# A change to a kernel

A Trainium2 kernel in Tile. Each change is traced through the code before it is run; then its result is given, and at the end why.

## The reference

~~~python
import numpy as np
def setup_inputs():
    batch, n_heads, seq_t, seq_s, channels = 8, 12, 512, 512, 64
    return {
        "x": np.random.randn(batch, n_heads, seq_t, channels).astype(np.float32),
        "y": np.random.randn(batch, n_heads, seq_s, channels).astype(np.float32),
    }
def reference(x: np.ndarray, y: np.ndarray) -> np.ndarray:
    return np.einsum('bhtc,bhsc->bhts', x, y).astype(np.float32)
import numpy as _np_drawn
_drawn = setup_inputs
def setup_inputs():
    _np_drawn.random.seed(105514959)
    return _drawn()
~~~

## The kernel

This version passes the check below.

~~~python
from contextlib import ExitStack
import concourse.bass as bass
import concourse.tile as tile
from concourse import bass_utils, mybir
from concourse._compat import with_exitstack
@with_exitstack
def kernel_body(
    ctx: ExitStack,
    tc: tile.TileContext,
    x: bass.AP,
    y: bass.AP,
    out: bass.AP,
):
    nc = tc.nc
    B, H, T, C = x.shape
    _, _, S, _ = y.shape
    P = 128
    G = 16
    Q = P // G
    R = T // Q
    NG = B * H // G
    NH = 2 * NG
    V = G // 4
    K = 8
    E = R // K
    D = 32
    SLOTS = 5
    N = K * S
    SINGLE = 2 * V - 2
    ALONE = [2, 3, 4, 5]
    SHARED = V * NH - V
    PAIRS = 4
    LATE = 10
    ROUND = [1, 2, 0]
    ROUNDS = [ROUND[n % 3] for n in range(LATE)]
    while len(ROUNDS) < (V * NH - SINGLE) // 2:
        ROUNDS += [PAIRS - 1, *ROUND[LATE % 3:], *ROUND[:LATE % 3]]
    LAST = 2 * ROUNDS[(V * NH - SINGLE) // 2 - 1]
    CUT = [S, 3 * S]
    LEFT = 2 * S
    fp32 = mybir.dt.float32
    bf16 = mybir.dt.bfloat16
    u32 = mybir.dt.uint32
    COPY = mybir.ActivationFunctionType.Copy
    assert C == 2 * D and S == T and R == 2 * D and Q * V == D
    assert N == R * C and NG > 2
    xf, yf, of = (a.rearrange("b h t c -> (b h t c)") for a in (x, y, out))
    xv, yv = (a.rearrange("(g p n) -> g p n", p=P, n=N) for a in (xf, yf))
    ov = of.rearrange("(o u h q n) -> o h q u n", u=2, h=V, q=Q * E, n=N)
    ow = of.rearrange("(o a j q n) -> o j q a n", a=4, j=2, q=Q * E, n=N)
    def buffer(name, width, dtype):
        return nc.alloc_sbuf_tensor(name, [P, width], dtype)[:, :]
    room = buffer("room", 2 * PAIRS * N, fp32)
    pairs = [room[:, 2 * n * N:2 * (n + 1) * N] for n in range(PAIRS)]
    slots = [p[:, j * N:(j + 1) * N] for p in pairs for j in range(2)]
    def spare(g, lo, hi):
        return slots[SLOTS + g - 1][:, lo * N // 4:hi * N // 4]
    spares = range(1, 2 * PAIRS - SLOTS + 1)
    xks = [
        spare(g, 0, 2).bitcast(bf16) if g in spares else buffer(f"xk{g}", R * C, bf16)
        for g in range(NG - 1)
    ]
    ybs = [
        [
            spare(g, 2 + h, 3 + h).bitcast(u32) if g in spares else buffer(f"yb{h}{g}", R // 2 * D, u32)
            for g in range(NG - 1 + h)
        ]
        for h in range(2)
    ]
    xbs = [buffer(f"xb{half}", K * E * D, u32) for half in range(2)]
    xTs = [buffer(f"xT{i}", K * D * E, u32) for i in range(2)]
    yTs = [buffer(f"yT{i}", D * R // 2, u32) for i in range(2)]
    pms = [nc.alloc_psum_tensor(f"pm{i}", [P, 4, S], fp32)[:, :, :] for i in range(2)]
    turns = [(0, 5), (5, 3), (8, 8)]
    engines = {"act": nc.scalar, "dve": nc.vector, "pool": nc.gpsimd, "pe": nc.tensor, "sp": nc.sync}
    sems, ticks, snaps, writer, readers = {}, {}, {}, {}, {}
    known, own = {e: {} for e in engines}, {e: {} for e in engines}
    def need(name, points, told=True):
        best = {}
        for p, v in points:
            if known[name].get(p, 0) < v:
                best[p] = max(best.get(p, 0), v)
        for p, v in list(best.items()):
            if any(snaps[q, w].get(p, 0) >= v for q, w in best.items() if q != p):
                del best[p]
        for p, v in best.items():
            if told:
                engines[name].wait_ge(sems[p], v)
            known[name][p] = v
            for q, w in snaps[p, v].items():
                known[name][q] = max(known[name].get(q, 0), w)
    def promise(name, reads, writes):
        points = [writer[r] for r in (*reads, *writes) if r in writer]
        points += [v for w in writes for v in readers.get(w, ())]
        if name == "pool" and name in ticks:
            points.append((name, ticks[name]))
        return points
    def record(name, p, step, reads, writes, queue=False):
        at = (p, ticks.get(p, 0) + step)
        ticks[p] = at[1]
        if not queue:
            own[name][p] = at[1]
        snaps[at] = {**known[name], **own[name], p: at[1]}
        for r in reads:
            readers.setdefault(r, []).append(at)
        for w in writes:
            writer[w], readers[w] = at, []
    def signal(p):
        if p not in sems:
            sems[p] = nc.alloc_semaphore(p)
        return sems[p]
    def emit(name, make, reads=(), writes=(), dma=None, by=None, step=1):
        need(name, promise(name, reads, writes))
        p = by or name
        if dma is not None:
            p, step = f"dma{dma}", 16
        made = make().then_inc(signal(p), step)
        record(name, p, step, reads, writes, dma is not None)
        return made.ins.name
    late = [f"dma{LAST}", "dmapool"]
    for p in late:
        signal(p)
    loaded = {}
    places = [0, 4, 3, 1, 2, 0, 4, 3, 1, 2, 4, 3]
    first = [0, 1, 2, 4, 0, 1]
    heads = [0, 2, 1, 3]
    held = {
        SLOTS + g - 1: [[("xk", g)], [("yb", h, g, ch) for h in range(2) for ch in range(2)]]
        for g in spares
    }
    in_front = ["dve", "pool", "dve", "act"]
    def copy(name, dst, src, reads, writes, by=None):
        emit(
            name,
            lambda: nc.scalar.activation(dst, src, COPY)
            if name == "act"
            else engines[name].tensor_copy(dst, src),
            reads,
            writes,
            by=by,
        )
    def both(*ids):
        return [("slot", i, pm) for i in ids for pm in range(2)]
    def place(ap, pattern):
        name = ap.tensor.name
        return mybir.PhysicalAccessPattern(
            ap=pattern, offset=ap.offset, dtype=ap.dtype, memref=name, memsetref=f"{name}_set"
        )
    def transfer(name, dst, src, to=None, of=None):
        to = to or dst.ap
        of = of or [src.ap[0], *[[1, 1]] * (len(to) - len(src.ap)), *src.ap[1:]]
        return engines[name].add_instruction(
            mybir.InstDMACopy(
                name=nc.get_next_instruction_name(),
                engine=engines[name].engine,
                ins=[place(src, of)],
                outs=[place(dst, to)],
                mode="Copy",
                cce_op=mybir.AluOpType.bypass,
                queue={"sp": "qSPDynamicHW", "pool": "qPoolDynamic"}[name],
            )
        )
    def load(n):
        i = loaded[n] = places[n]
        return emit(
            "sp",
            lambda: nc.sync.dma_start(slots[i], (yv if n % 2 else xv)[n // 2]),
            writes=both(i),
            dma=i,
        )
    def compress(n):
        i = loaded.pop(n)
        g = n // 2
        if n % 2 == 0:
            xk = g % (NG - 1)
            copy("act", xks[xk], slots[i], both(i), [("xk", xk)])
            return
        ys = slots[i].rearrange("p (r c) -> p r c", c=C)
        for half in range(2):
            b = g % (NG - 1 + half)
            yv2 = ybs[half][b].bitcast(bf16).rearrange("p (j c w) -> p j w c", j=R // 2, w=2)
            for ch in range(2):
                copy(
                    in_front[2 * half + ch] if n < 2 * NG - 1 or ch == 0 else "pool",
                    yv2[ch * 64:(ch + 1) * 64],
                    ys[half * 64:(half + 1) * 64, :, ch * D:(ch + 1) * D].rearrange(
                        "p (j w) c -> p j w c", w=2
                    ),
                    both(i),
                    [("yb", half, b, ch)],
                )
    def mix(i, name, part):
        g, half = divmod(i, 2)
        ch, u = divmod(part, 2)
        lo = half * 64 + u * D
        xk = g % (NG - 1)
        xv2 = xbs[half].bitcast(bf16).rearrange("p (k e c u) -> p k e c u", k=K, e=E, u=2)
        copy(
            name,
            xv2[part * D:(part + 1) * D, :, :, :, u],
            xks[xk].rearrange("p (e k c) -> p k e c", e=E, k=K)[lo:lo + D, :, :, ch * D:(ch + 1) * D],
            [("xk", xk)],
            [("xb", half, part)],
        )
    def transposes(i):
        g, half = divmod(i, 2)
        b = g % (NG - 1 + half)
        emit(
            "dve",
            lambda: nc.vector.transpose(
                xTs[half].rearrange("p (k r e) -> p k e r", k=K, e=E),
                xbs[half].rearrange("p (k e c) -> p k e c", k=K, e=E),
            ),
            [("xb", half, part) for part in range(4)],
            [("xT", half)],
        )
        emit(
            "dve",
            lambda: nc.vector.transpose(
                yTs[half].rearrange("p (r j) -> p j r", r=D),
                ybs[half][b].rearrange("p (j c) -> p j c", c=D),
            ),
            [("yb", half, b, ch) for ch in range(2)],
            [("yT", half)],
            by="made",
            step=V,
        )
    def products(half, h, k):
        xT = xTs[half].bitcast(bf16).rearrange("p (k h m) -> p k h m", k=K, h=V)
        yT = yTs[half].bitcast(bf16)
        for j in range(4):
            last = nc.tensor.matmul(
                pms[k // 4][:, j, :], xT[:, k + j, h, :], yT[:, h * S:(h + 1) * S],
                start=True, stop=True,
            )
        return last
    def all_products():
        with nc.Fori(1, V * NH + 1, 2 * V, engines=[nc.tensor.engine]) as first:
            for half in range(2):
                for j, h in enumerate(heads):
                    at = half * V + j
                    if j == 0:
                        nc.tensor.wait_ge(sems["made"], first + (half * V + V - 1))
                    for p in range(2):
                        nc.tensor.wait_ge(sems[f"free{p}"], first + at)
                        products(half, h, 4 * p).then_inc(signal("pe"), 1)
    def part(name, dst, src, k, reads, dma):
        assert src.ap[0][1] == 2 * k and dst.ap[0][1] == k
        emit(
            name, lambda: transfer(name, dst, src, dst.ap),
            reads=reads, dma=dma,
        )
    def shares(o, s):
        to, mine = ov[o // V, heads[o % V]], slots[s]
        def odd(name, b, e, k, lo, hi):
            p = 4 * e + 32 * b + (32 if e > 7 else 0)
            n = 2 * k
            dst = to[p // 2:p // 2 + n, 1, lo:hi].rearrange("(k i) n -> k i n", i=2)
            part(name, dst, mine[p + 1:p + 2 * n:2, lo:hi], k, both(s), "pool" if name == "pool" else s)
        for b in range(2):
            for e, k in turns:
                odd("pool", b, e, k, 0, N if e else CUT[b])
        for b in range(2):
            odd("sp", b, 0, 4, CUT[b], N - b * LEFT)
    remade = [
        (1, CUT[1], (N - LEFT - CUT[1]) // 3, 4, 13, 3, 0),
        (1, N - LEFT, LEFT, 20, 8, 5, 0),
        (0, CUT[0], (N - CUT[0]) // 8, 4, 0, 8, 0),
    ]
    def lies(e):
        return 4 * e + (32 if e > 7 else 0)
    def again():
        half, h = SHARED // V % 2, heads[SHARED % V]
        xT = xTs[half].bitcast(bf16)
        yT = yTs[half].bitcast(bf16)
        for b, first, width, n, e, k, skip in remade:
            for q in range(4 * k // n - 1, -1, -1):
                begin, end = first + q * width, first + (q + 1) * width
                cuts = sorted({begin, end, *range(begin + (S - skip) % S, end, S), *(c for c in range(0, N, S) if begin < c < end)})
                top = lies(e) + (q + 1) * n
                for lo, hi in zip(cuts, cuts[1:]):
                    stop = (lo // S * V + h) * P + 32 * b + 20
                    at = lo - begin + skip
                    assert at // S == (hi - begin + skip - 1) // S
                    last = nc.tensor.matmul(
                        pms[0][:top, at // S, at % S:at % S + hi - lo],
                        xT[:, stop - top:stop],
                        yT[:, h * S + lo % S:h * S + lo % S + hi - lo], start=True, stop=True,
                    )
        return last
    def rest():
        half = SHARED // V % 2
        to = ov[SHARED // V, heads[SHARED % V]]
        top = lies(16)
        mine = xks[0][:top].bitcast(fp32)[:, :LEFT]
        emit("pe", again, [("xT", half), ("yT", half)], [("pm", 0)])
        copy("dve", mine, pms[0][:top, :LEFT // S].rearrange("p j s -> p (j s)"), [("pm", 0)], [("xk", 0)])
        for b, first, width, n, e, k, skip in sorted(remade, key=lambda r: r[4]):
            row, pieces = 16 * b + 10 - n // 2, 4 * k // n
            dst = to[row:row + n // 2, 1, first:first + pieces * width]
            dst = dst.rearrange("i (k n) -> k i n", k=k) if n == 4 else dst.rearrange("(k i) n -> k i n", k=k)
            p = lies(e)
            part("pool", dst, mine[p + 1:p + 4 * k:2, skip:skip + width], k, [("xk", 0)], "pool")
    def store(o):
        i, j = divmod(o, V)
        if o == SHARED:
            s = 2 * ROUNDS[(o - SINGLE) // 2]
            shares(o, s)
        elif o == SHARED + 1:
            n = ROUNDS[(o - SINGLE) // 2]
            emit(
                "sp", lambda: transfer("sp", ow[i, heads[j - 1]][:, :2], pairs[n][::2]),
                reads=both(2 * n, 2 * n + 1), dma=2 * n,
            )
            emit(
                "sp", lambda: transfer("sp", ov[i, heads[j]][:, 1], slots[2 * n + 1][1::2]),
                reads=both(2 * n + 1), dma=2 * n + 1,
            )
        elif o in ALONE:
            s = first[o]
            emit("sp", lambda: nc.sync.dma_start(ov[i, heads[j]], slots[s]), reads=both(s), dma=s)
        elif o % 2:
            n = first[o] // 2 if o < SINGLE else ROUNDS[(o - SINGLE) // 2]
            emit(
                "sp", lambda: transfer("sp", ow[i, heads[j - 1]], pairs[n]),
                reads=both(2 * n, 2 * n + 1), dma=2 * n,
            )
    def result(o):
        s = first[o] if o < SINGLE else 2 * ROUNDS[(o - SINGLE) // 2] + o % 2
        ot = slots[s].rearrange("p (r s) -> p r s", s=S)
        for k in range(0, K, 4):
            pm = k // 4
            half = o // V % 2
            reads, writes = [("xT", half), ("yT", half)], [("pm", pm)]
            signal("pe")
            need("pe", promise("pe", reads, writes), told=False)
            record("pe", "pe", 1, reads, writes)
            copy(
                "dve" if o == V * NH - 1 else "act", ot[:, k:k + 4, :], pms[pm],
                [("pm", pm)], [("slot", s, pm), *(held[s][pm] if s in held else ())], by=f"free{pm}",
            )
        store(o)
    def prepare(i):
        if i < NH:
            transposes(i)
        if i + 1 < NH:
            for part in range(4):
                mix(i + 1, "dve", part)
    for n in range(SLOTS):
        tc.no_tile_sem_insts.add(load(n))
    tc.close()
    tc.compile()
    for p in range(2):
        nc.scalar.nop().then_inc(signal(f"free{p}"), 1)
        ticks[f"free{p}"] = 1
    for half, name in enumerate(("dve", "pool")):
        emit(
            name,
            lambda: engines[name].memset(xbs[half], 0.0),
            writes=[("xb", half, part) for part in range(4)],
        )
    for n in range(2 * NG):
        if n > 7:
            result(n - 8)
        compress(n)
        mix(n // 4, "pool", n % 4)
        if n == 4:
            transposes(0)
        if n < 5:
            load(n + SLOTS)
        elif n in (6, 8):
            load(n // 2 + 7)
        if n == 9:
            transposes(1)
    prepare(2)
    for o in range(V, V * NH):
        result(o)
        if o % V == V - 1:
            prepare(o // V + 2)
    all_products()
    rest()
    emit("sp", nc.sync.nop)
    for points in ([p for p in sems if p not in late], late):
        need("pool", [(p, ticks[p]) for p in points])
        numbers = [sems[p].num for p in points]
        assert max(numbers) - min(numbers) == len(points) - 1
        nc.gpsimd.sem_clear(range(min(numbers), max(numbers) + 1))
_INS = ['x', 'y']
_OUTS = [((8, 12, 512, 512), 'float32')]
def kernel(**inputs):
    import numpy as _np
    import concourse.bacc as _bacc
    import concourse.tile as _tile
    from concourse import mybir as _mybir
    from concourse.bass_utils import run_bass_kernel_spmd as _run
    nc = _bacc.Bacc("TRN2", target_bir_lowering=False, num_devices=1)
    arrays, args = {}, []
    for name in _INS:
        a = _np.ascontiguousarray(inputs[name])
        if a.dtype.kind in "iu":
            a = a.astype(_np.int64)
        arrays[f"in_{name}_dram"] = a
        args.append(nc.dram_tensor(f"in_{name}_dram", a.shape, _mybir.dt.from_np(a.dtype), kind="ExternalInput").ap())
    for i, (shape, dtype) in enumerate(_OUTS):
        dt = _mybir.dt.from_np(_np.dtype(dtype))
        args.append(nc.dram_tensor(f"out_{i}_dram", shape, dt, kind="ExternalOutput").ap())
    with _tile.TileContext(nc) as tc:
        kernel_body(tc, *args)
    r = _run(nc, [arrays], core_ids=[0])
    got = tuple(r.results[0][f"out_{i}_dram"] for i in range(len(_OUTS)))
    return got[0]
~~~

## The check

Each version is built for the chip and then run in the instruction-level simulator with its race detector on. The run must end, and the outputs must be finite and agree with the reference within bounds. A version can fail by a data race, a semaphore race, a deadlock, NaN or inf, wrong values, a read of memory that it has not written, or a refusal by the build. The simulator fills memory that was never written with NaN and refuses most reads of bytes that still belong to an earlier tile. Tile gives a tile its slot at its first write; tiles of one tag take their slots in the order in which the code first writes them, while other ready work may be reordered; a deadlock over slots is found when the kernel is built. The race detector takes semaphore waits and drains, with what follows from them, as order. Queue order serves between TensorE's matmuls and transposes, except in the row-tile case below; on another engine it does not order a compute instruction's write after an earlier compute instruction's read, whatever the distance. It also counts as data races, when nothing orders them, two engines on one PSUM bank and 32-partition quadrant, reads included; two matmuls from different row tiles of one tiling mode into one bank and quadrant; and two Pool instructions in which different Q7 cores both read or both write the same 16 partitions, the cores being counted from each operand's start partition. A wait on an engine's compute instruction covers its earlier compute instructions. Most reads of SBUF or PSUM bytes last written under another tensor's name are refused, padding included.

## Change 1, to the kernel above

~~~diff
--- before.py
+++ after.py
@@ -36,7 +36,6 @@
     while len(ROUNDS) < (V * NH - SINGLE) // 2:
         ROUNDS += [PAIRS - 1, *ROUND[LATE % 3:], *ROUND[:LATE % 3]]
     LAST = 2 * ROUNDS[(V * NH - SINGLE) // 2 - 1]
-    CUT = [S, 3 * S]
     LEFT = 2 * S
     fp32 = mybir.dt.float32
     bf16 = mybir.dt.bfloat16
@@ -71,6 +70,7 @@
     xTs = [buffer(f"xT{i}", K * D * E, u32) for i in range(2)]
     yTs = [buffer(f"yT{i}", D * R // 2, u32) for i in range(2)]
     pms = [nc.alloc_psum_tensor(f"pm{i}", [P, 4, S], fp32)[:, :, :] for i in range(2)]
+    passed = buffer("passed", 2 * 16, u32)
     turns = [(0, 5), (5, 3), (8, 8)]
     engines = {"act": nc.scalar, "dve": nc.vector, "pool": nc.gpsimd, "pe": nc.tensor, "sp": nc.sync}
     sems, ticks, snaps, writer, readers = {}, {}, {}, {}, {}
@@ -123,7 +123,7 @@
     loaded = {}
     places = [0, 4, 3, 1, 2, 0, 4, 3, 1, 2, 4, 3]
     first = [0, 1, 2, 4, 0, 1]
-    heads = [0, 2, 1, 3]
+    heads = [1, 3, 0, 2]
     held = {
         SLOTS + g - 1: [[("xk", g)], [("yb", h, g, ch) for h in range(2) for ch in range(2)]]
         for g in spares
@@ -252,20 +252,26 @@
         )
     def shares(o, s):
         to, mine = ov[o // V, heads[o % V]], slots[s]
-        def odd(name, b, e, k, lo, hi):
+        def odd(name, b, e, k, hi=N):
             p = 4 * e + 32 * b + (32 if e > 7 else 0)
             n = 2 * k
-            dst = to[p // 2:p // 2 + n, 1, lo:hi].rearrange("(k i) n -> k i n", i=2)
-            part(name, dst, mine[p + 1:p + 2 * n:2, lo:hi], k, both(s), "pool" if name == "pool" else s)
+            dst = to[p // 2:p // 2 + n, 1, :hi].rearrange("(k i) n -> k i n", i=2)
+            part(name, dst, mine[p + 1:p + 2 * n:2, :hi], k, both(s), "pool" if name == "pool" else s)
         for b in range(2):
             for e, k in turns:
-                odd("pool", b, e, k, 0, N if e else CUT[b])
+                if e:
+                    odd("pool", b, e, k)
+                else:
+                    emit(
+                        "pool", lambda: transfer("pool", passed[:2 * k, 16 * b:16 * (b + 1)], xbs[0][:2 * k, :16]),
+                        [("xb", 0, 0)], [("passed", b)], "pool",
+                    )
         for b in range(2):
-            odd("sp", b, 0, 4, CUT[b], N - b * LEFT)
+            odd("sp", b, 0, 4, N - b * LEFT)
     remade = [
-        (1, CUT[1], (N - LEFT - CUT[1]) // 3, 4, 13, 3, 0),
+        (1, 0, (N - LEFT) // 3, 4, 13, 3, 0),
         (1, N - LEFT, LEFT, 20, 8, 5, 0),
-        (0, CUT[0], (N - CUT[0]) // 8, 4, 0, 8, 0),
+        (0, 0, N // 8, 4, 0, 8, 0),
     ]
     def lies(e):
         return 4 * e + (32 if e > 7 else 0)
~~~

### Trace

1. Hunks in order.
 - `CUT` goes.
 - A 128-byte SBUF buffer `passed` (32 u32 per partition) is added.
 - `heads` becomes `[1, 3, 0, 2]`, which touches PE order, store destinations and `again()`.
 - In `shares`, `odd` loses `lo`. The two Pool transfers with `e == 0` become copies from `xbs[0]` into `passed`, and the SP transfers start at column 0.
 - `remade` starts at column 0, with new widths.

2. Space. Constants: NG = 6, NH = 12, V = 4, Q = 8, R = 64, E = 8, N = 4096.
 - `room` is 8·4096·4 = 131072 bytes per partition.
 - `xk` outside the spares (g = 0, 4) is 16384, and five `yb` buffers of 4096 are 20480.
 - `xbs` is 16384, `xTs` 16384 and `yTs` 8192.
 - The sum is 208896, and with `passed` 209024. The Trainium skill's SBUF page gives about 208 KiB usable, so about 3,800 bytes remain.

3. Does the new `heads` keep results and destinations together? PE takes `for j, h in enumerate(heads)`, and `store` uses `heads[j]` for the same j, so the single stores agree. For pairs, `ow` splits the u·4+h index as a·2+j.
 - At o = 1, `ow[0, heads[0]]` is j = 1, with a = 0..3 meaning (u0,h1), (u0,h3), (u1,h1), (u1,h3).
 - The even slot holds head 1 and the odd slot head 3, the same arrangement heads 0 and 2 had.
 - At o = 3 and 5 the stores are single (ALONE). At o = 47, `heads[2]` = 0 selects heads 0 and 2.
 - At o = 45, `ow[11, 1][:, :2]` takes the u = 0 rows of heads 1 and 3, and `ov[11, 3][:, 1]` the odd rows of head 3.
 The permutation is consistent.

4. SHARED = 44 is now head 1. Do the transfers still cover its odd rows (u = 1, 64 rows of 4096 columns)?
 - Pool, e = 5, k = 3: p = 20 and 52, rows 10–15 and 26–31.
 - Pool, e = 8, k = 8: p = 64 and 96, rows 32–47 and 48–63.
 - SP, b = 0: p = 0, `mine[1:16:2]`, rows 0–7, columns 0–4095.
 - SP, b = 1: p = 32, rows 16–23, columns 0–3071.
 - Still to come from `rest`: rows 8–9 in full, rows 24–25 to column 3072, and rows 16–25 from 3072.

5. `rest` with the new `remade`.
 - `(0, 0, 512, 4, 0, 8, 0)`: row = 0+10−2 = 8, two rows, 8·512 = 4096 columns.
 - `(1, 0, 1024, 4, 13, 3, 0)`: row = 24, two rows, 3·1024 = 3072 columns.
 - `(1, 3072, 1024, 20, 8, 5, 0)`: row = 16, ten rows, one piece of 1024.
 All are covered, with no overlap in DRAM. `part` asserts source count 2k and destination count k: `mine[1:32:2]` is 16 = 2·8, `mine[85:96:2]` is 6 = 2·3, `mine[65:84:2]` is 10 = 2·5. All hold.

6. Does `xT[:, stop - top:stop]` go below zero now that columns start at 0? With h = 1, `stop = (lo // S * 4 + 1) * 128 + 32 * b + 20`.
 - Third entry, lo = 0, q = 0: stop = 148, top = 4. At q = 7, k = 7: stop = 3732, top = 32.
 - First entry, q = 0: lo = 0, stop = 180, top = `lies(13)`+4 = 88, so the start is 92.
 - First entry, q = 2: lo = 2048, top = 96, stop = 2228.
 - Second entry: lo = 3072, stop = 3252, top = 84.
 No start is negative. With head 0, the first columns would have had stop 20 or 52, so the two hunks belong together.

7. Do the right rows land? For the third entry, PSUM rows 4q..4q+3 come from the last four columns of the slice, m = 16..19. The odd ones, 17 and 19, are output rows 8 and 9.
 - First entry: rows 84+4q.. come from m = 48..51, output rows 24 and 25.
 - Second entry: rows 64..83 come from m = 32..51, output rows 16–25.
 - Order on PE is top 96, 92, 88, then 84, then 32 down to 4. Each later write touches only rows below those already final.
 Every matmul uses `start=True` and nothing accumulates, so the flags do no harm.

8. Cuts and banks. The third entry has width 512, so each piece is one cut with `at` = 0, bank 0. First and second split at +512, `at` 0 and 512, banks 0 and 1; the assert on `at // S` holds. The copy reads `pms[0][:96, :2]`: the q = 2 matmuls of the first entry write rows 0–95 of both banks, so nothing unwritten is read. `mine` is 1024 fp32 = 4096 bytes inside the 8192 bytes of `xk0`. The moving operand is `yT[:, 512 + ...]`, head 1, whole within 512.

9. PE against other engines at `again()`: `emit("pe", again, ..., [("pm", 0)])` brings in the last reader of `pm` 0, the DVE copy at o = 47, through `free0`. That wait is new to PE, so it is issued. The DVE copy then waits on `pe`. The row tile is always the full 128 rows, so queue order serves among the matmuls.

10. The new Pool copies. `emit("pool", lambda: ..., [("xb", 0, 0)], [("passed", b)], "pool")` puts `dma` in fifth position, as the signature has it. `k` = 5, so source and destination are each 10 partitions of 16 u32, equal shapes, and the lambda runs at once.
 - Who wrote those bytes? `memset(xbs[0])` fills everything, then `mix` part 0 writes partitions 0–31 of the same tensor.
 - The last writer is `mix(10, "dve", 0)`, from `prepare(9)` after o = 31. `promise` adds that DVE tick and Pool waits on it unless it is already known; the mix had itself waited for its predecessors.
 - Does anything write `xb0` afterwards? `prepare(10)` mixes half 1, and `prepare(11)` and later mix nothing. There is no later writer.

11. Could `passed` race? b = 0 writes words 0–15 and b = 1 words 16–31; they are disjoint, and nothing reads them.

12. Semaphores. Pool still issues six transfers in `shares`, then three in `rest`; `dmapool` counts 16 each. Is any intermediate value waited on? Later writers of slot 44's buffer, `xb0` or the same words of `passed` would need one, but results 46 and 47 use another pair, no mix remains and the two copies write disjoint words of `passed`. Only the final total is waited on before `sem_clear`, and `ticks` follows the actual emits. Allocation order of the `late` semaphores is untouched, so the contiguity assert holds.

13. Slot order: the first slot read on Pool is now the e = 5 transfer, and it carries `both(s)`, so it waits on both `free` counts. The SP reads carry it too.

14. Weighing: no fault was found. The riskiest new access is the DMA read of `xbs[0]`, closed by `[("xb", 0, 0)]` in the reads; next is the stationary slice near column 0, closed by h = 1 in `stop`. The forecast is a pass, the remaining doubt being the space margin and the builder's view of the small copy.

Verdict before the run: it passes the check (chance of passing: 88 in 100).

### Result

The version passed the check.

## Why change 1 passed

A near version failed with a semaphore race:

~~~text
SemaphoreRace: Pool (I-552) waits for semaphore $101 dmapool >= 16, which can be met by Pool (I-547) (incremented it to 16) and also by Pool (I-550) (incremented it to 48): on hardware the wait may pass after either.
~~~

From that version to this one:

~~~diff
--- before.py
+++ after.py
@@ -71,5 +71,5 @@
     yTs = [buffer(f"yT{i}", D * R // 2, u32) for i in range(2)]
     pms = [nc.alloc_psum_tensor(f"pm{i}", [P, 4, S], fp32)[:, :, :] for i in range(2)]
-    passed = buffer("passed", 16, u32)
+    passed = buffer("passed", 2 * 16, u32)
     turns = [(0, 5), (5, 3), (8, 8)]
     engines = {"act": nc.scalar, "dve": nc.vector, "pool": nc.gpsimd, "pe": nc.tensor, "sp": nc.sync}
@@ -264,6 +264,6 @@
                 else:
                     emit(
-                        "pool", lambda: transfer("pool", passed[:2 * k], xbs[0][:2 * k, :16]),
-                        [("xb", 0, 0)], ["passed"], "pool",
+                        "pool", lambda: transfer("pool", passed[:2 * k, 16 * b:16 * (b + 1)], xbs[0][:2 * k, :16]),
+                        [("xb", 0, 0)], [("passed", b)], "pool",
                     )
         for b in range(2):
~~~

The easiest place to break is the pair of small Pool copies. Each adds 16 to `dmapool`, with two larger transfers between them, so before the second copy the count can stand at 16 or 32 with transfers in flight, or already at 48.

`promise` adds `writer[r]` for every written name. Here the names are `("passed", b)`: the second copy writes a name with no earlier writer, so no wait on `dmapool` is issued. Dropping that wait is sound because `passed[:2 * k, 16 * b:16 * (b + 1)]` gives the copies words 0–15 and 16–31.

The near version used `["passed"]` and the same 16 words for both. The second copy then had to wait on the first writer's point, which is the message's wait for `dmapool >= 16`. I-552 is likely that second copy, I-547 the first, and I-550 the transfer ending at 48. The deciding rule is the one behind the message: a wait must not be one that an increment it did not count can meet, unless that increment is ordered after the wait or after the increments that the wait counted. The Trainium skill's DMA page agrees, since in-flight DMAs sharing one semaphore can fill each other's count.

The remaining `dmapool` wait is the final total, nine transfers or 144, after which nothing is pending. Head 1 keeps every slice start in `again()` non-negative; the smallest is 180 − 88 = 92.

On a chip. No chip run of this version is shown, and a pass in the simulator leaves that open.

The trace in hindsight. The forecast was right. Steps 11 and 12 decided it: disjoint words for the two copies, and no intermediate `dmapool` value waited on. Step 10 quotes `[("passed", b)]`, but no step says that the separate names are what keep a wait from being issued; step 14 ranked the read of `xbs[0]` first instead. Step 13 is loose: `need` issues only the `free1` wait, because that point's snapshot already covers `free0`. The space sum (208896 plus 128), the row ranges, the slice ends 148, 180, 2228, 3252 and 3732, and the copy's 96 rows all recount. The pass settles step 14's doubts about space and the small copy in the build and simulator only. No step rested on left-out lines.

To carry over. When several DMAs in flight on one queue share a completion semaphore, check that a new scratch destination's dependency names do not create a wait on an intermediate count while an increment it does not count is ordered neither after the wait nor after the increments it counts, and that any name split is matched by disjoint bytes.
